# A change to a kernel

A Trainium2 kernel in Tile for eight cores. Each change is traced through the code before it is run; then its result is given, and at the end why.

## The reference

~~~python
import jax, jax.numpy as jnp
from jax import lax
import numpy as np
D_MODEL = 2048
BATCH = 1
SEQ = 256
DEPTH = 1
D_POOL = D_MODEL // 2
POOL_WINDOWS = (2, 4, 8, 16)
POOL_GROUPS = len(POOL_WINDOWS)
POOL_GW = D_POOL // POOL_GROUPS
D_HGRN = D_MODEL // 2
HGRN_HEAD_DIM = 128
HGRN_HEADS = D_HGRN // HGRN_HEAD_DIM
CHUNK = 64
D_IN = D_POOL + 4 * D_HGRN + 2 * D_MODEL
D_FF = ((8 * D_MODEL // 3 + 127) // 128) * 128
CONV_WIDTH = 3
PLE_DIM = 256
EPS = 1e-6
kernel_name = "hybrid_pool_hgrn2_gated_block"
def rms_norm(x, w):
    xf = x.astype(jnp.float32)
    y = xf * lax.rsqrt(jnp.mean(xf * xf, axis=-1, keepdims=True) + EPS)
    return (y * w.astype(jnp.float32)).astype(x.dtype)
def multiscale_pool(u, w_mix, scale):
    B, S, _ = u.shape
    uf = u.astype(jnp.float32)
    cs0 = jnp.concatenate([jnp.zeros((B, 1, D_POOL), jnp.float32), jnp.cumsum(uf, axis=1)], axis=1)
    pos = jnp.arange(1, S + 1, dtype=jnp.float32)
    outs = []
    for g, w in enumerate(POOL_WINDOWS):
        c0 = cs0[..., g * POOL_GW:(g + 1) * POOL_GW]
        upper = c0[:, 1:]
        lower = jnp.concatenate([jnp.zeros((B, w - 1, POOL_GW), jnp.float32), c0[:, :S - w + 1]], axis=1)
        cnt = jnp.minimum(pos, float(w))[None, :, None]
        outs.append((upper - lower) / cnt)
    pooled = jnp.stack(outs, axis=2)
    d = (pooled - uf.reshape(B, S, POOL_GROUPS, POOL_GW)).astype(u.dtype)
    y = jnp.einsum('bsgc,gcd->bsgd', d, w_mix).reshape(B, S, D_POOL)
    return y * scale
def hgrn2(q, f_logit, inp, g, lb, norm_w):
    B, S, _ = q.shape
    H, Dh, C = HGRN_HEADS, HGRN_HEAD_DIM, CHUNK
    N = S // C
    f32 = jnp.float32
    lbf = lb.astype(f32)
    fl = f_logit.astype(f32)
    f = lbf + (1.0 - lbf) * jax.nn.sigmoid(fl)
    log_f = jnp.log(f)
    k = (1.0 - lbf) * jax.nn.sigmoid(-fl)
    def to_chunks(t):
        t = t.astype(f32).reshape(B, N, C, H, Dh)
        return jnp.transpose(t, (1, 0, 3, 2, 4))
    qc, kc, vc = to_chunks(q), to_chunks(k), to_chunks(inp)
    bc = jnp.cumsum(to_chunks(log_f), axis=-2)
    mask = jnp.tril(jnp.ones((C, C), dtype=bool))[:, :, None]
    def step(state, xs):
        q_, k_, v_, b_ = xs
        o_inter = jnp.einsum('bhtk,bhkv->bhtv', q_ * jnp.exp(b_), state)
        diff = b_[:, :, :, None, :] - b_[:, :, None, :, :]
        decay = jnp.exp(jnp.where(mask, diff, -jnp.inf))
        scores = jnp.einsum('bhtk,bhtsk,bhsk->bhts', q_, decay, k_)
        o = o_inter + jnp.einsum('bhts,bhsv->bhtv', scores, v_)
        b_last = b_[:, :, -1:, :]
        new_state = jnp.exp(b_last[:, :, 0, :])[..., None] * state + \
            jnp.einsum('bhsk,bhsv->bhkv', k_ * jnp.exp(b_last - b_), v_)
        return new_state, o
    state0 = jnp.zeros((B, H, Dh, Dh), f32)
    _, o = lax.scan(step, state0, (qc, kc, vc, bc))
    o = jnp.transpose(o, (1, 0, 3, 2, 4)).reshape(B, S, H, Dh)
    o = o * lax.rsqrt(jnp.mean(o * o, axis=-1, keepdims=True) + EPS)
    o = o * norm_w.astype(f32).reshape(H, Dh)
    o = o.reshape(B, S, D_HGRN) * jax.nn.silu(g.astype(f32))
    return o.astype(q.dtype)
def causal_depthwise_conv(z, w, b):
    S = z.shape[1]
    zp = jnp.pad(z, ((0, 0), (CONV_WIDTH - 1, 0), (0, 0)))
    y = b
    for j in range(CONV_WIDTH):
        y = y + w[j] * zp[:, j:j + S]
    return y
def setup_float32(seed: int = 0) -> dict:
    key = jax.random.key(0)
    ks = jax.random.split(key, 24)
    f32 = jnp.float32
    def nrm(k, shape, scale):
        return jax.random.normal(k, shape, f32) * scale
    L = DEPTH
    return {
        "x": nrm(ks[0], (BATCH, SEQ, D_MODEL), 1.0),
        "p": nrm(ks[1], (DEPTH, BATCH, SEQ, PLE_DIM), 1.0),
        "ln_mix_w": 1.0 + nrm(ks[2], (L, D_MODEL), 0.02),
        "w_in": nrm(ks[3], (L, D_MODEL, D_IN), D_MODEL ** -0.5),
        "pool_mix_w": nrm(ks[4], (L, POOL_GROUPS, POOL_GW, POOL_GW), POOL_GW ** -0.5),
        "pool_scale": 1.0 + nrm(ks[5], (L, D_POOL), 0.02),
        "hgrn_lb_logits": nrm(ks[6], (DEPTH + 1, D_HGRN), 0.1),
        "hgrn_norm_w": 1.0 + nrm(ks[7], (L, D_HGRN), 0.02),
        "w_branch_a": nrm(ks[8], (L, D_POOL, D_MODEL), D_POOL ** -0.5),
        "w_branch_b": nrm(ks[9], (L, D_HGRN, D_MODEL), D_HGRN ** -0.5),
        "w_out": nrm(ks[10], (L, D_MODEL, D_MODEL), D_MODEL ** -0.5),
        "ln_ffn_w": 1.0 + nrm(ks[11], (L, D_MODEL), 0.02),
        "w_up": nrm(ks[12], (L, D_MODEL, 2 * D_FF), D_MODEL ** -0.5),
        "conv_w": nrm(ks[13], (L, CONV_WIDTH, 2 * D_FF), CONV_WIDTH ** -0.5),
        "conv_b": nrm(ks[14], (L, 2 * D_FF), 0.01),
        "w_down": nrm(ks[15], (L, D_FF, D_MODEL), D_FF ** -0.5),
        "ln_ple_w": 1.0 + nrm(ks[16], (L, D_MODEL), 0.02),
        "w_ple_gate": nrm(ks[17], (L, D_MODEL, D_MODEL), D_MODEL ** -0.5),
        "w_ple": nrm(ks[18], (L, PLE_DIM, D_MODEL), PLE_DIM ** -0.5),
        "ln_final_w": 1.0 + nrm(ks[19], (D_MODEL,), 0.02),
    }
def reference_float32(x, p, ln_mix_w, w_in, pool_mix_w, pool_scale, hgrn_lb_logits, hgrn_norm_w,
              w_branch_a, w_branch_b, w_out, ln_ffn_w, w_up, conv_w, conv_b, w_down,
              ln_ple_w, w_ple_gate, w_ple, ln_final_w):
    lb_all = jnp.cumsum(jax.nn.softmax(hgrn_lb_logits.astype(jnp.float32), axis=0), axis=0)
    split_idx = [D_POOL + j * D_HGRN for j in range(5)] + [D_POOL + 4 * D_HGRN + D_MODEL]
    for i in range(DEPTH):
        h = rms_norm(x, ln_mix_w[i])
        proj = h @ w_in[i]
        u_pool, q, f_logit, inp, g, gate_a, gate_b = jnp.split(proj, split_idx, axis=-1)
        y_a = multiscale_pool(u_pool, pool_mix_w[i], pool_scale[i]) @ w_branch_a[i]
        y_b = hgrn2(q, f_logit, inp, g, lb_all[i], hgrn_norm_w[i]) @ w_branch_b[i]
        merged = jax.nn.sigmoid(gate_a) * y_a + jax.nn.sigmoid(gate_b) * y_b
        x = x + merged @ w_out[i]
        h2 = rms_norm(x, ln_ffn_w[i])
        u = causal_depthwise_conv(h2 @ w_up[i], conv_w[i], conv_b[i])
        u_gate, u_val = jnp.split(u, 2, axis=-1)
        x = x + (jax.nn.silu(u_gate) * u_val) @ w_down[i]
        h3 = rms_norm(x, ln_ple_w[i])
        x = x + jax.nn.sigmoid(h3 @ w_ple_gate[i]) * (p[i] @ w_ple[i])
    return rms_norm(x, ln_final_w)
_drawn_inputs = setup_float32
def setup_float32(seed=0):
    import zlib
    import numpy as np
    out = dict(_drawn_inputs(seed))
    spreads = {}
    factors = {'ln_mix_w': 3.473,
     'pool_scale': 59.1,
     'hgrn_norm_w': 78.232,
     'ln_ffn_w': 14.316,
     'conv_b': 27.988,
     'ln_ple_w': 200.0,
     'ln_final_w': 24.504,
     'w_ple_gate': 22.832,
     'p': 8.0,
     'w_ple': 8.0}
    for name, (base, spread) in spreads.items():
        noise = np.random.default_rng([zlib.crc32(name.encode()), seed]).standard_normal(out[name].shape)
        drawn = base * np.exp(spread * noise) if base else spread * noise
        out[name] = __import__('jax').numpy.asarray(drawn.astype(out[name].dtype))
    for name, factor in factors.items():
        out[name] = (out[name] * factor).astype(out[name].dtype)
    return out
def setup_inputs():
    return {k: jnp.asarray(v).astype(jnp.bfloat16) for k, v in setup_float32(0).items()}
def reference(**inputs):
    out = reference_float32(**{k: v.astype(jnp.float32) for k, v in inputs.items()})
    return jax.tree.map(lambda v: v.astype(jnp.bfloat16), out)
~~~

## The kernel

This version passes the check below.

~~~python
from concourse import mybir
import concourse.bass as bass
from concourse.alu_op_type import AluOpType as ALU
from concourse.masks import make_identity
AF = mybir.ActivationFunctionType
ET = mybir.EngineType
BF = mybir.dt.bfloat16
F32 = mybir.dt.float32
I32 = mybir.dt.int32
U8 = mybir.dt.uint8
R3 = ("core_a", "core_b", "hbm")
GROUPS = [list(range(8))]
EPS = 1e-6
FC = 688
def input_shard_spec():
    return {
        "pool_mix_w": (None, ("core_a", "core_b"), None, "hbm"),
        "pool_scale": (None, R3),
        "hgrn_lb_logits": (None, R3),
        "hgrn_norm_w": (None, R3),
        "w_branch_a": (None, None, R3),
        "w_branch_b": (None, None, R3),
        "w_out": (None, None, R3),
        "ln_ffn_w": (None, R3),
        "w_down": (None, None, R3),
        "ln_ple_w": (None, R3),
        "w_ple_gate": (None, None, R3),
        "w_ple": (None, None, R3),
        "ln_final_w": (R3,),
    }
def kernel(tc, ins, outs):
    nc = tc.nc
    with (
        tc.sbuf_pool(name="sb", bufs=1) as sb,
        tc.sbuf_pool(name="rot", bufs=2) as rot,
        tc.psum_pool(name="pm", bufs=4) as pm,
        tc.psum_pool(name="pt", bufs=2) as pt,
    ):
        ag1 = [sb.tile([128, 8, 256], BF, name=f"ag1{i}") for i in range(2)]
        ag2 = [sb.tile([128, 8, 136], F32, name=f"ag2{h}") for h in range(2)]
        ag3 = [sb.tile([128, 8, 136], F32, name=f"ag3{h}") for h in range(2)]
        ag4 = ag1 + [sb.tile([128, 8, 256], BF, name=f"ag4{j}") for j in range(2, 6)]
        recvs = [*ag1, *ag2, *ag3, *ag4[2:]]
        with (
            tc.manual_schedule(engines={ET.PE, ET.Activation, ET.DVE, ET.Pool, ET.SP}),
            tc.collective(replica_groups=GROUPS, shared_outs=[t[:] for t in recvs], sems=16) as cc,
        ):
            body(tc, nc, ins, outs[0], sb, rot, pm, pt, cc, ag1, ag2, ag3, ag4)
def body(tc, nc, ins, out, sb, rot, pm, pt, cc, ag1, ag2, ag3, ag4):
    V, S, G, T, SP = nc.vector, nc.scalar, nc.gpsimd, nc.tensor, nc.sync
    ag5, ag6 = ag2, ag3
    XY = mybir.AxisListType.XY
    def psum(shape, dt=F32):
        return pm.tile(shape, dt, name="mm", tag="mm")
    def plv(shape, dt=F32):
        return pm.tile(shape, dt, name="lv", tag="lv", bufs=2)
    def ptr(shape, dt=BF):
        return pt.tile(shape, dt, name="tr", tag="tr")
    def b16(t):
        return t[:].bitcast(BF)
    def kx(ag, k):
        return b16(ag)[:, k // 2, (k % 2) * 128:(k % 2) * 128 + 128]
    sems = iter(cc.sems)
    tick = sb.tile([1, 8], F32, name="tick")
    def gather(dst, src):
        s = next(sems)
        cc.remote_dma_broadcast_einops(dst, src, remote_sem=s, repeat="R p f -> S p R f")
        cc.wait_inc(s, 16, acquire=[dst])
        return G.memset(tick[:], 0.0)
    wq = []
    smalls = []
    def wload(o, i, depth=4, after=()):
        d = SP.dma_start(out=o, in_=i)
        if len(wq) >= depth:
            tc.add_manual_dep(
                d.ins, wq[-depth].ins.name,
                mybir.DependencyInfo(mybir.DependencyClass.Sync, mybir.DependencyReason.DATA),
                reason="keep the load queue short")
        for t in after:
            tc.add_manual_dep(
                d.ins, t.ins.name,
                mybir.DependencyInfo(mybir.DependencyClass.Sync, mybir.DependencyReason.DATA),
                reason="exchanges first")
        wq.append(d)
        if smalls:
            o, i = smalls.pop(0)
            SP.dma_start(out=o, in_=i)
    def warm(n):
        pw_ = plv([128, 256])
        for _ in range(n):
            T.matmul(pw_[:], wrm[:, 0:128], wrm[:], start=True, stop=True)
    H = [slice(0, 128), slice(128, 256)]
    ti = sb.tile([128, 128], I32, name="ti", tag="gl")
    si = sb.tile([128, 128], I32, name="si", tag="tg")
    G.iota(ti[:], pattern=[[1, 128]], base=0, channel_multiplier=0)
    G.iota(si[:], pattern=[[0, 128]], base=0, channel_multiplier=1)
    xt = [sb.tile([128, 2048], BF, name=f"xt{h}", tag=f"xt{h}") for h in range(2)]
    for h in range(2):
        for q in range(2):
            wload(xt[h][:, q * 1024:(q + 1) * 1024], ins["x"][0, H[h], q * 1024:(q + 1) * 1024])
    vrow = sb.tile([16, 128], BF, name="vrow")
    S.dma_start(out=vrow[:], in_=ins["ln_mix_w"][0, :].rearrange("(k p) -> k p", p=128))
    lbrow = sb.tile([2, 128], BF, name="lbrow")
    smalls.append((lbrow[:], ins["hgrn_lb_logits"][:, :]))
    pid = SP.partition_id()
    win = ins["w_in"]
    def sect(name, base, width, pieces):
        t = sb.tile([128, 16, width], BF, name=name, tag=name)
        n = 16 // pieces
        for i in range(pieces):
            wload(t[:, i * n:(i + 1) * n, :],
                  win[0, i * n * 128:(i + 1) * n * 128, bass.ds(base, width)].rearrange("(k p) n -> p k n", p=128))
        return t
    def rows(t, src, pieces, *after):
        n = t.shape[1] // pieces
        for i in range(pieces):
            wload(t[:, i * n:(i + 1) * n, :], src[i * n * 128:(i + 1) * n * 128, :].rearrange("(k p) n -> p k n", p=128), after=after)
    w_f = sect("w_f", pid * 128 + 2048, 128, 4)
    w_u = sect("w_u", (pid // 2) * 256, 256, 4)
    vrow2 = sb.tile([6, 128], BF, name="vrow2")
    smalls.append((vrow2[4:5, :], ins["hgrn_norm_w"][:, :]))
    smalls.append((vrow2[5:6, :], ins["pool_scale"][:, :]))
    smalls.append((vrow2[0:2, :], ins["ln_ffn_w"][0, :].rearrange("(k p) -> k p", p=128)))
    smalls.append((vrow2[2:4, :], ins["ln_ple_w"][0, :].rearrange("(k p) -> k p", p=128)))
    w_q = sect("w_q", pid * 128 + 1024, 128, 4)
    wmix = sb.tile([128, 2, 128], BF, name="wmix")
    wload(wmix[:], ins["pool_mix_w"][0, 0].rearrange("(k p) n -> p k n", p=128))
    w_ga = sect("w_ga", pid * 256 + 5120, 256, 4)
    w_i = sect("w_i", pid * 128 + 3072, 128, 4)
    w_g = sect("w_g", pid * 128 + 4096, 128, 4)
    w_gb = sect("w_gb", pid * 256 + 7168, 256, 4)
    wbb = sb.tile([128, 8, 256], BF, name="wbb", tag="wbb")
    rows(wbb, ins["w_branch_b"][0], 2)
    wba = sb.tile([128, 8, 256], BF, name="wba", tag="wba")
    rows(wba, ins["w_branch_a"][0], 2)
    wo = sb.tile([128, 16, 256], BF, name="wo")
    rows(wo[:, 0:8], ins["w_out"][0, 0:1024, :], 2)
    wrm = sb.tile([128, 256], BF, name="wrm")
    V.memset(wrm[:], 0.0)
    warm(12)
    ident = sb.tile([128, 128], BF, name="ident")
    make_identity(nc, ident[:])
    nhalf = sb.tile([128, 2], F32, name="nhalf")
    G.memset(nhalf[:], -0.5)
    t16 = sb.tile([128, 16], F32, name="t16")
    G.iota(t16[:], pattern=[[1, 16]], base=1, channel_multiplier=0, allow_small_or_imprecise_dtypes=True)
    V.tensor_tensor(ti[:], ti[:], si[:], op=ALU.bitwise_xor)
    xr = sb.tile([128, 128], F32, name="xr")
    V.tensor_copy(xr[:], ti[:])
    G.affine_select(out=xr[:], in_=xr[:], pattern=[[1, 128]], compare_op=ALU.is_ge, fill=-1.0, base=0, channel_multiplier=-1)
    identf = sb.tile([128, 128], F32, name="identf")
    make_identity(nc, identf[:])
    onesf = sb.tile([128, 128], F32, name="onesf")
    G.memset(onesf[:], 1.0)
    onec = sb.tile([128, 1], BF, name="onec")
    G.memset(onec[:], 1.0)
    oneb = sb.tile([1, 128], BF, name="oneb")
    G.memset(oneb[:], 1.0)
    crow = sb.tile([24, 2, 128], BF, name="crow")
    G.memset(crow[:], 0.0)
    sd = sb.tile([128, 256], F32, name="sd", tag="sd")
    G.memset(sd[:], 1.0)
    Ssb = sb.tile([128, 2, 128], BF, name="Ssb")
    G.memset(Ssb[:], 0.0)
    msk = {}
    for L in (0, 1, 2, 4, 8, 16, 32, 64):
        m = sb.tile([128, 128], U8, name=f"msk{L}")
        V.tensor_scalar(out=m[:], in0=xr[:], scalar1=float(L), scalar2=None, op0=ALU.is_ge)
        msk[L] = m
    ss = sb.tile([128, 2, 2], F32, name="ss")
    sqd = sb.tile([128, 1024], BF, name="sqd", tag="sqd")
    for h, kk in ((0, 0), (0, 1), (1, 0)):
        S.activation(sqd[:], xt[h][:, kk * 1024:(kk + 1) * 1024], AF.Square, accum_out=ss[:, h, kk:kk + 1])
    vec = sb.tile([128, 26], F32, name="vec")
    lbv = sb.tile([128, 2], F32, name="lbv")
    hT = sb.tile([128, 16, 256], BF, name="hT", tag="hT")
    rs = sb.tile([128, 2], F32, name="rs")
    rsh = sb.tile([128, 2], F32, name="rsh")
    rb1 = sb.tile([128, 256], F32, name="rb1", tag="rb1")
    def pow_rs(dst, ssum, scale, w=1):
        V.tensor_scalar(out=ssum, in0=ssum, scalar1=scale, scalar2=EPS, op0=ALU.mult, op1=ALU.add)
        G.tensor_tensor(dst, ssum, nhalf[:, 0:w], op=ALU.pow)
    def spread_diag(col):
        dg = rot.tile([128, 128], F32, name="dg")
        V.tensor_scalar(out=dg[:], in0=identf[:], scalar1=col, scalar2=None, op0=ALU.mult)
        return dg
    def spread(rb, h, col, dg=None):
        dg = spread_diag(col) if dg is None else dg
        pr = plv([128, 128])
        T.matmul(pr[:], onesf[:], dg[:], start=True, stop=True)
        S.activation(rb[:, H[h]], pr[:], AF.Copy)
    sst = sb.tile([128, 2], F32, name="sst")
    bm = sb.tile([128, 4, 272], BF, name="bm", tag="bm")
    for g in range(4):
        G.memset(bm[:, g, 0:256], 0.5 ** (g + 1))
    G.affine_select(out=bm[:, :, 0:256], in_=bm[:, :, 0:256], pattern=[[0, 4], [1, 256]], compare_op=ALU.is_ge, fill=0.0, base=0, channel_multiplier=-1)
    for g in range(4):
        wn = 2 << g
        o = bm[:, g, 0:256]
        G.affine_select(out=o, in_=o, pattern=[[-1, 256]], compare_op=ALU.is_ge, fill=0.0, base=wn - 1, channel_multiplier=1)
        G.affine_select(out=o, in_=o, pattern=[[1, 256]], compare_op=ALU.not_equal, fill=1.0 / wn - 1.0, base=0, channel_multiplier=-1)
    sqd2 = sb.tile([128, 1024], BF, name="sqd2", tag="sqd2")
    for h in range(2):
        for kk in range(2):
            p = ptr([128, 8, 128]) if h == 0 else psum([128, 8, 128], BF)
            for k in range(8):
                T.transpose(p[:, k, :], xt[h][:, (kk * 8 + k) * 128:(kk * 8 + k + 1) * 128], ident[:])
            if h + kk == 0:
                pv = plv([128, 16], BF)
                T.transpose(pv[:], vrow[:], ident[0:16, 0:16])
                V.tensor_copy(vec[:, 0:16], pv[:])
            ks = kk * 8
            V.tensor_tensor(hT[:, ks:ks + 6, H[h]], p[:, 0:6, :], vec[:, ks:ks + 6].unsqueeze(2).to_broadcast([128, 6, 128]), op=ALU.mult)
            for k in range(6, 8):
                S.activation(hT[:, ks + k, H[h]], p[:, k, :], AF.Copy, scale=vec[:, ks + k:ks + k + 1])
    V.scalar_tensor_tensor(sqd2[:], xt[1][:, 1024:2048], 1.0, xt[1][:, 1024:2048], op0=ALU.mult, op1=ALU.mult, accum_out=ss[:, 1, 1:2])
    V.tensor_tensor(sst[:], ss[:, :, 0], ss[:, :, 1], op=ALU.add)
    pow_rs(rs[:], sst[:], 1.0 / 2048, 2)
    plb = plv([128, 2], BF)
    T.transpose(plb[:], lbrow[:], ident[0:2, 0:2])
    V.tensor_copy(lbv[:], plb[:])
    lbd = sb.tile([128, 1], F32, name="lbd")
    V.tensor_sub(lbd[:], lbv[:, 0:1], lbv[:, 1:2])
    lbt = sb.tile([128, 1], F32, name="lbt")
    S.activation(lbt[:], lbd[:], AF.Tanh, scale=0.5)
    c1 = sb.tile([128, 3], F32, name="c1")
    V.tensor_scalar(out=c1[:, 0:1], in0=lbt[:], scalar1=-0.25, scalar2=0.25, op0=ALU.mult, op1=ALU.add)
    V.tensor_scalar(out=c1[:, 1:2], in0=lbt[:], scalar1=0.25, scalar2=-0.25, op0=ALU.mult, op1=ALU.add)
    V.tensor_scalar(out=c1[:, 2:3], in0=lbt[:], scalar1=0.25, scalar2=0.75, op0=ALU.mult, op1=ALU.add)
    dgs = [spread_diag(rs[:, h:h + 1]) for h in range(2)]
    V.tensor_scalar(out=rsh[:], in0=rs[:], scalar1=0.5, scalar2=None, op0=ALU.mult)
    cinv = sb.tile([128, 4, 16], F32, name="cinv")
    for g in range(4):
        V.tensor_scalar(out=cinv[:, g, :], in0=t16[:], scalar1=float(2 << g), scalar2=None, op0=ALU.min)
    V.reciprocal(cinv[:], cinv[:])
    G.affine_select(out=cinv[:], in_=cinv[:], pattern=[[0, 4], [1, 16]], compare_op=ALU.is_ge, fill=0.0, base=0, channel_multiplier=-1)
    for g in range(4):
        o = cinv[:, g, :]
        G.affine_select(out=o, in_=o, pattern=[[-1, 16]], compare_op=ALU.is_ge, fill=0.0, base=(2 << g) - 1, channel_multiplier=1)
    opid = G.partition_id()
    xo = sb.tile([128, 2, 256], BF, name="xo")
    for h in range(2):
        G.tensor_copy(xo[:, h, :], xt[h][:, bass.ds(opid * 256, 256)])
    def proj(w, c0, o, ks=range(16)):
        for k in ks:
            T.matmul(o, w[:, k, c0:c0 + 128], hT[:, k, :], start=(k == 0), stop=(k == 15))
    def projt(w, o, h, ks=range(16)):
        for k in ks:
            T.matmul(o, hT[:, k, H[h]], w[:, k, :], start=(k == 0), stop=(k == 15))
    p_f = psum([128, 256])
    proj(w_f, 0, p_f[:])
    ut = sb.tile([128, 2, 256], BF, name="ut")
    p_u = psum([128, 2, 256])
    for kk in range(4):
        for h in range(2):
            for k in range(kk * 4, kk * 4 + 4):
                T.matmul(p_u[:, h, :], hT[:, k, H[h]], w_u[:, k, :], start=(h == 0 and k == 0), stop=(h == 1 and k == 15))
    for h in range(2):
        spread(rb1, h, None, dgs[h])
    fl = sb.tile([128, 256], F32, name="fl")
    V.tensor_tensor(fl[:], p_f[:], rb1[:], op=ALU.mult)
    th = sb.tile([128, 256], F32, name="th", tag="th")
    S.activation(th[:], fl[:], AF.Tanh, scale=0.5)
    pd = sb.tile([128, 256], F32, name="pd")
    V.tensor_scalar(out=pd[:], in0=th[:], scalar1=c1[:, 0:1], scalar2=c1[:, 2:3], op0=ALU.mult, op1=ALU.add)
    kb = sb.tile([128, 256], BF, name="kb")
    V.tensor_scalar(out=kb[:], in0=th[:], scalar1=c1[:, 1:2], scalar2=c1[:, 0:1], op0=ALU.mult, op1=ALU.add)
    p_q = psum([128, 256])
    proj(w_q, 0, p_q[:])
    qb = sb.tile([128, 256], BF, name="qb")
    V.tensor_tensor(qb[:], p_q[:], rb1[:], op=ALU.mult)
    def half(t, L, h):
        return t[:].rearrange("p (b h l) -> p b h l", h=2, l=L)[:, :, h, :]
    S01 = sb.tile([128, 128], BF, name="S01")
    abs_ = {}
    tots = {}
    def level_tot(L):
        tots[L] = sb.tile([128, 128 // L], F32, name=f"tot{L}")
        S.activation(tots[L][:].unsqueeze(2), half(pd, L, 1)[:, :, L - 1:L], AF.Copy)
    def level_prep(L):
        ab = sb.tile([128, 256], BF, name=f"ab{L}")
        V.tensor_tensor(half(ab, L, 1), half(qb, L, 1), half(pd, L, 1), op=ALU.mult)
        G.tensor_tensor(half(ab, L, 0), half(kb, L, 0), half(sd, L, 0), op=ALU.mult)
        if L < 128:
            nb = 128 // L
            V.tensor_tensor(half(pd, L, 1), half(pd, L, 1), half(pd, L, 0)[:, :, L - 1:L].to_broadcast([128, nb, L]), op=ALU.mult)
            G.tensor_tensor(half(sd, L, 0), half(sd, L, 0), tots[L][:].unsqueeze(2).to_broadcast([128, nb, L]), op=ALU.mult)
            if L < 64:
                level_tot(2 * L)
        abs_[L] = ab
    def level_mm(L):
        lhs, rhs = (kb, qb) if L == 0 else (abs_[L], abs_[L])
        if L < 128:
            ps = plv([128, 2, 128])
            for i in range(2):
                T.matmul(ps[:, i, :], lhs[:, H[i]], rhs[:, H[i]], start=True, stop=True)
            V.copy_predicated(Ssb[:], msk[L][:].unsqueeze(1).to_broadcast([128, 2, 128]), ps[:])
        else:
            ps = plv([128, 128])
            T.matmul(ps[:], lhs[:, H[0]], rhs[:, H[1]], start=True, stop=True)
            S.activation(S01[:], ps[:], AF.Copy)
    for h in range(2):
        S.activation(ut[:, h, :], p_u[:, h, :], AF.Copy, scale=rs[:, h:h + 1])
    vt = sb.tile([128, 2, 128], BF, name="vt")
    p_ig = [psum([128, 2, 128]) for _ in range(2)]
    def i_mm(h):
        projt(w_i, p_ig[h][:, 0, :], h)
        S.activation(vt[:, h, :], p_ig[h][:, 0, :], AF.Copy, scale=rs[:, h:h + 1])
    gl = sb.tile([128, 2, 128], F32, name="gl", tag="gl")
    tg = sb.tile([128, 2, 128], F32, name="tg", tag="tg")
    def g_mm(h):
        projt(w_g, p_ig[h][:, 1, :], h)
        S.activation(gl[:, h, :], p_ig[h][:, 1, :], AF.Copy, scale=rs[:, h:h + 1])
        S.activation(tg[:, h, :], p_ig[h][:, 1, :], AF.Tanh, scale=rsh[:, h:h + 1])
    p_d = psum([128, 2, 256])
    db = sb.tile([128, 2, 256], BF, name="db")
    pay1 = sb.tile([128, 2, 256], BF, name="pay1")
    pga = psum([128, 2, 256])
    def pool_mm():
        for ct in range(2):
            cs = H[ct]
            T.matmul(p_d[:, ct, 0:16], ut[:, 0, cs], bsel[:, 256:272], start=True, stop=True)
            T.matmul(p_d[:, ct, 16:128], ut[:, 0, cs], bsel[:, 16:128], start=True, stop=True)
            T.matmul(p_d[:, ct, 128:256], ut[:, 0, cs], bsel[:, 128:256], start=True, stop=False)
            T.matmul(p_d[:, ct, 128:256], ut[:, 1, cs], bsel[:, 0:128], start=False, stop=True)
        S.activation(db[:], p_d[:], AF.Copy)
    def mix_mm():
        p_y = psum([128, 256])
        for k in range(2):
            T.matmul(p_y[:], wmix[:, k, :], db[:, k, :], start=(k == 0), stop=(k == 1))
        S.activation(pay1[:, 0, :], p_y[:], AF.Copy, scale=vec[:, 21:22])
    bsel = sb.tile([128, 272], BF, name="bsel")
    gpid = V.partition_id()
    gi = gpid // 2
    def vec2():
        pv2 = ptr([128, 6])
        T.transpose(pv2[:], vrow2[:], ident[0:6, 0:6])
        S.activation(vec[:, 16:22], pv2[:], AF.Copy)
        V.tensor_tensor(bm[:, :, 256:272], cinv[:], identf[:, 0:16].unsqueeze(1).to_broadcast([128, 4, 16]), op=ALU.subtract)
        V.tensor_copy(bsel[:], bm[:, bass.ds(gi, 1), :].squeeze(1))
    def ga_mm(q, cts=(0, 1)):
        for ct in cts:
            for k in range(q * 4, q * 4 + 4):
                T.matmul(pga[:, ct, :], w_ga[:, k, H[ct]], hT[:, k, :], start=(ct == 0 and k == 0), stop=(ct == 1 and k == 15))
    ga_mm(0, (0,))
    fill = [[vec2, lambda: ga_mm(0, (1,)), lambda: ga_mm(1, (0,))], [lambda: ga_mm(1, (1,)), lambda: ga_mm(2, (0,))], [pool_mm, lambda: ga_mm(2, (1,))],
            [mix_mm, lambda: ga_mm(3)], [lambda: i_mm(0)], [lambda: i_mm(1)], [lambda: g_mm(0)], [], [lambda: g_mm(1)]]
    level_tot(1)
    level_prep(1)
    for L in (0, 1, 2, 4, 8, 16, 32, 64, 128):
        if 0 < 2 * L <= 128 and L:
            level_prep(2 * L)
        level_mm(L)
        for f in fill.pop(0):
            f()
        if L == 8:
            gather(ag1[0][:], pay1[:, 0, :])
    gs = sb.tile([128, 2, 128], F32, name="gs", tag="gs")
    V.scalar_tensor_tensor(gs[:], tg[:], 1.0, gl[:], op0=ALU.add, op1=ALU.mult)
    p_o = psum([128, 2, 128])
    T.matmul(p_o[:, 0, :], Ssb[:, 0, :], vt[:, 0, :], start=True, stop=True)
    T.matmul(p_o[:, 1, :], Ssb[:, 1, :], vt[:, 1, :], start=True, stop=False)
    T.matmul(p_o[:, 1, :], S01[:], vt[:, 0, :], start=False, stop=True)
    oss = sb.tile([128, 2], F32, name="oss")
    osq = sb.tile([128, 2, 128], F32, name="osq", tag="osq")
    for i in range(2):
        S.activation(osq[:, i, :], p_o[:, i, :], AF.Square, accum_out=oss[:, i:i + 1])
    ors = sb.tile([128, 2], F32, name="ors")
    pow_rs(ors[:], oss[:], 1.0 / 128, 2)
    yb = sb.tile([128, 2, 128], BF, name="yb")
    for i in range(2):
        V.scalar_tensor_tensor(yb[:, i, :], p_o[:, i, :], ors[:, i:i + 1], gs[:, i, :], op0=ALU.mult, op1=ALU.mult)
    pgb = psum([128, 2, 256])
    proj(w_gb, 0, pgb[:, 0, :])
    p_yb = ptr([128, 2, 128])
    for i in range(2):
        T.transpose(p_yb[:, i, :], yb[:, i, :], ident[:])
    V.tensor_scalar(out=pay1[:, 1, :], in0=p_yb[:].rearrange("p a b -> p (a b)"), scalar1=vec[:, 20:21], scalar2=0.5, op0=ALU.mult, op1=ALU.mult)
    t1 = gather(ag1[1][:], pay1[:, 1, :])
    for j in range(4):
        src = (ins["conv_w"][0, j:j + 1, :] if j < 3 else ins["conv_b"][0:1, :]).rearrange("a (s c) -> a s c", s=2)
        smalls.append((crow[5 * j:5 * j + 5, :, :], src[0, :, bass.ds(pid * FC, 640)].rearrange("s (k p) -> k s p", p=128)))
    for a, n, src in ((20, 3, ins["conv_w"][0]), (23, 1, ins["conv_b"])):
        smalls.append((crow[a:a + n, 0, :].rearrange("a (s c) -> a s c", s=2)[:, :, 0:48],
                       src.rearrange("a (s c) -> a s c", s=2)[:, :, bass.ds(pid * FC + 640, 48)]))
    rows(wo[:, 8:16], ins["w_out"][0, 1024:2048, :], 2, t1)
    proj(w_gb, 128, pgb[:, 1, :])
    tgate = []
    for pg in (pga, pgb):
        t = sb.tile([128, 2, 256], F32, name=f"tgate{len(tgate)}")
        V.tensor_tensor(t[:], pg[:], rb1[:].unsqueeze(1).to_broadcast([128, 2, 256]), op=ALU.mult)
        S.activation(t[:], t[:], AF.Tanh, scale=0.5)
        tgate.append(t)
    p_x = ptr([128, 2, 256])
    for ct in range(2):
        for h in range(2):
            T.transpose(p_x[:, ct, H[h]], xo[:, h, H[ct]], ident[:])
    x1 = sb.tile([128, 2, 256], F32, name="x1")
    S.activation(x1[:], p_x[:], AF.Copy)
    wup = ins["w_up"]
    gcol, vcol = pid * FC, pid * FC + 5504
    w_u1 = [sb.tile([128, 4, 2, 384], BF, name=f"w_u1{i}", tag=("w_u10", "w_u11", "w_u", "w_ga")[i]) for i in range(4)]
    w_u2 = [sb.tile([128, 4, 2, 304], BF, name=f"w_u2{i}", tag=("xt0", "xt1", "w_u22", "w_u23")[i]) for i in range(4)]
    pin = sb.tile([128, 2, 256], BF, name="pin")
    wload(pin[:], ins["p"][0, 0].rearrange("(t p) n -> p t n", p=128))
    wp = sb.tile([128, 2, 256], BF, name="wp", tag="osq")
    wload(wp[:], ins["w_ple"][0].rearrange("(k p) n -> p k n", p=128))
    fw = sb.tile([1, 256], BF, name="fw")
    wload(fw[:], ins["ln_final_w"][:].unsqueeze(0))
    ul = []
    for t, n, o in ((w_u1, 384, 0), (w_u2, 304, 384)):
        for s, b in ((0, gcol), (1, vcol)):
            for i in range(4):
                ul.append((t[i][:, :, s, :], wup[0, i * 512:(i + 1) * 512, bass.ds(b + o, n)].rearrange("(k p) n -> p k n", p=128)))
    def uload(n, *after):
        for _ in range(n):
            wload(*ul.pop(0), after=after)
    uload(1)
    for h in range(2):
        pay2 = sb.tile([128, 256], BF, name=f"pay2{h}")
        for ct in range(2):
            pb = psum([128, 2, 128])
            m = rot.tile([128, 2, 128], F32, name="m", tag="u0")
            for i, (w, j) in enumerate(((wbb, 1), (wba, 0))):
                for r in range(8):
                    T.matmul(pb[:, i, :], w[:, r, H[ct]], ag1[j][:, r, H[h]], start=(r == 0), stop=(r == 7))
            for i, j in ((0, 1), (1, 0)):
                V.scalar_tensor_tensor(m[:, i, :], tgate[j][:, ct, H[h]], 1.0, pb[:, i, :], op0=ALU.add, op1=ALU.mult)
            V.tensor_tensor(pay2[:, H[ct]], m[:, 0, :], m[:, 1, :], op=ALU.add)
        t2 = gather(b16(ag2[h])[:, :, 0:256], pay2[:])
    uload(2, t2)
    p_p = ptr([128, 2, 256])
    for ct in range(2):
        for h in range(2):
            T.transpose(p_p[:, ct, H[h]], pin[:, h, H[ct]], ident[:])
    pT = sb.tile([128, 2, 256], BF, name="pT", tag="tg")
    S.activation(pT[:], p_p[:], AF.Copy)
    pw = sb.tile([128, 2, 256], F32, name="pw", tag="bm")
    fwb = sb.tile([128, 256], F32, name="fwb", tag="gl")
    cv = sb.tile([128, 2, 4, 6], F32, name="cv")
    def ple_mm():
        p_c = ptr([128, 2, 24])
        for s in range(2):
            T.transpose(p_c[:, s, :], crow[:, s, :], ident[0:24, 0:24])
        S.activation(cv[:, :, :, 0:5], p_c[:, :, 0:20].rearrange("p s (a b) -> p s a b", a=4), AF.Copy)
        S.activation(cv[:, :, :, 5:6], p_c[:, :, 20:24].unsqueeze(3), AF.Copy)
        p_w = plv([128, 2, 256])
        for h in range(2):
            for k in range(2):
                T.matmul(p_w[:, h, :], pT[:, k, H[h]], wp[:, k, :], start=(k == 0), stop=(k == 1))
        S.activation(pw[:], p_w[:], AF.Copy, scale=0.5)
        p_fw = plv([128, 256])
        T.matmul(p_fw[:], oneb[:], fw[:], start=True, stop=True)
        S.activation(fwb[:], p_fw[:], AF.Copy)
    def norm_payload(h, x, wcol, name, mms, psums):
        pay = sb.tile([128, 136], F32, name=f"{name}{h}")
        sq = rot.tile([128, 2, 128], BF, name="sq")
        for ct in range(2):
            mms[ct]()
            V.scalar_tensor_tensor(x[:, ct, H[h]], psums[ct][:], 0.5, x[:, ct, H[h]], op0=ALU.mult, op1=ALU.add)
            S.activation(sq[:, ct, :], x[:, ct, H[h]], AF.Square)
            V.tensor_scalar(out=b16(pay)[:, ct * 128:(ct + 1) * 128], in0=x[:, ct, H[h]], scalar1=vec[:, wcol + ct:wcol + ct + 1], scalar2=None, op0=ALU.mult)
        mms[2]()
        pq = plv([128, 1])
        for ct in range(2):
            T.matmul(pq[:], sq[:, ct, :], onec[:], start=(ct == 0), stop=(ct == 1))
        V.tensor_copy(pay[:, 128:136], pq[:].to_broadcast([128, 8]))
        return pay
    def col_rstd(ag, name, n=1):
        ssq = rot.tile([128, 1], F32, name="ssq")
        V.tensor_reduce(out=ssq[:], in_=ag[:, :, 128:128 + n], axis=XY, op=ALU.add)
        rc = sb.tile([128, 1], F32, name=name)
        pow_rs(rc[:], ssq[:], 1.0 / 2048)
        return rc
    rb3 = sb.tile([128, 256], F32, name="rb3", tag="rb1")
    pos = [[psum([128, 128]) for _ in range(2)] for _ in range(2)]
    def out_mm(h, ct):
        for k in range(16):
            T.matmul(pos[h][ct][:], wo[:, k, H[ct]], kx(ag2[h], k), start=(k == 0), stop=(k == 15))
    pay3 = norm_payload(0, x1, 16, "pay3", (lambda: out_mm(0, 0), lambda: out_mm(0, 1), lambda: out_mm(1, 0)), pos[0])
    t3 = gather(ag3[0][:], pay3[:])
    uload(1, t3)
    pay3 = norm_payload(1, x1, 16, "pay3", (lambda: None, lambda: out_mm(1, 1), ple_mm), pos[1])
    t3 = gather(ag3[1][:], pay3[:])
    uload(len(ul), t3)
    wd = []
    wdv = ins["w_down"][0].rearrange("(r c) n -> c r n", c=FC)
    for j in range(6):
        n = 128 if j < 5 else 48
        t = sb.tile([128, 8, 256], BF, name=f"wd{j}", tag=("w_f", "w_q", "w_i", "w_g", "hT", "wd5")[j])
        for i in range(2):
            wload(t[0:n, i * 4:(i + 1) * 4], wdv[j * 128:j * 128 + n, i * 4:(i + 1) * 4], 3)
        wd.append(t)
    zt = [sb.tile([128, 258], F32, name=f"z{i}") for i in range(4)]
    for z in zt:
        V.memset(z[:, 0:2], 0.0)
    w_ur = sb.tile([128, 16, 112], BF, name="w_ur")
    V.memset(w_ur[:, :, 48:64], 0.0)
    nz = [0]
    def up(lhs, pz, hs=(0, 1)):
        for h in hs:
            for k in range(16):
                T.matmul(pz[:, H[h]], lhs(k), kx(ag3[h], k), start=(k == 0), stop=(k == 15))
    def conv(pz, m, s, ct, post=None):
        z = zt[nz[0] % 4]
        nz[0] += 1
        V.tensor_tensor(z[0:m, 2:258], pz[0:m, :], rb3[0:m, :], op=ALU.mult)
        if post:
            post()
        u = rot.tile([128, 256], F32, name=f"u{nz[0] % 2}")
        S.activation(u[0:m, :], z[0:m, 2:258], AF.Identity, scale=cv[0:m, s, 2, ct:ct + 1], bias=cv[0:m, s, 3, ct:ct + 1])
        V.scalar_tensor_tensor(u[0:m, :], z[0:m, 1:257], cv[0:m, s, 1, ct:ct + 1], u[0:m, :], op0=ALU.mult, op1=ALU.add)
        V.scalar_tensor_tensor(u[0:m, :], z[0:m, 0:256], cv[0:m, s, 0, ct:ct + 1], u[0:m, :], op0=ALU.mult, op1=ALU.add)
        return u
    sgs = {}
    def silu2(j, ug, m):
        sg = sb.tile([128, 256], F32, name=f"sgk{j}", tag=f"sgk{(0, 1, 2, 0, 1, 2)[j]}")
        sgs[j] = sg
        S.activation(sg[0:m, :], ug, AF.Tanh, scale=0.5)
        return lambda: V.scalar_tensor_tensor(sg[0:m, :], sg[0:m, :], 1.0, ug, op0=ALU.add, op1=ALU.mult)
    def glu(j, uv, m):
        pay4 = sb.tile([128, 256], BF, name=f"pay4{j}")
        def post():
            V.tensor_tensor(pay4[0:m, :], sgs[j][0:m, :], uv, op=ALU.mult)
            return gather(ag4[j][0:m], pay4[0:m, :])
        return post
    def wcol(j, s):
        if j < 3:
            return lambda k: w_u1[k // 4][:, k % 4, s, j * 128:(j + 1) * 128]
        return lambda k: w_u2[k // 4][:, k % 4, s, (j - 3) * 128:(j - 2) * 128]
    post = None
    pzs = [psum([128, 256]) for _ in range(2)]
    for h in range(2):
        for j in range(2):
            up(wcol(j, 0), pzs[j], (h,))
        spread(rb3, h, col_rstd(ag3[h], f"rc3{h}")[:])
    for st in ("g0", "g1", "g2", "v0", "v1", "v2", "g3", "g4", "v3", "r5", "v4"):
        j, kind = int(st[1]), st[0]
        pz = pzs[j] if st in ("g0", "g1") else psum([128, 256])
        if kind == "r":
            up(lambda k: w_ur[:, k, :], pz[0:112])
        elif st not in ("g0", "g1"):
            up(wcol(j, "gv".index(kind)), pz)
        if kind == "r":
            u = conv(pz, 112, 0, 5, post)
            silu2(5, u[0:48, :], 48)()
            post = glu(5, u[64:112, :], 48)
        elif kind == "g":
            u = conv(pz, 128, 0, j, post)
            post = silu2(j, u[:], 128)
        else:
            u = conv(pz, 128, 1, j, post)
            post = glu(j, u[:], 128)
        if st == "v2":
            for i in range(4):
                for s in range(2):
                    G.tensor_copy(w_ur[:, i * 4:i * 4 + 4, s * 64:s * 64 + 48], w_u2[i][:, :, s, 256:304])
    t4 = post()
    wg = [sb.tile([128, 8, 256], BF, name=f"wg{i}", tag=("wba", "wbb")[i]) for i in range(2)]
    for i in range(2):
        rows(wg[i], ins["w_ple_gate"][0, i * 1024:(i + 1) * 1024, :], 2, t4)
    UNITS = (0, 1, 2, 3, 5, 4)
    x2 = x1
    pdn = {}
    def down(h, ct, js=UNITS):
        if (h, ct) not in pdn:
            pdn[h, ct] = psum([128, 128]) if h == 0 else ptr([128, 128], F32)
        for j in js:
            n = 128 if j < 5 else 48
            for r in range(8):
                T.matmul(pdn[h, ct][:], wd[j][0:n, r, H[ct]], ag4[j][0:n, r, H[h]], start=(j == 0 and r == 0), stop=(j == 4 and r == 7))
    x2t = sb.tile([128, 2, 256], F32, name="x2t", tag="sqd")
    def finish_down(h, first, mid):
        pay5 = norm_payload(h, x2, 18, "pay5", (first, lambda: down(h, 1, LATE), mid), [pdn[h, 0], pdn[h, 1]])
        gather(ag5[h][:], pay5[:])
    def x2_tok(h):
        p2 = plv([128, 256])
        for ct in range(2):
            T.matmul(p2[:, H[ct]], x2[:, ct, H[h]], identf[:], start=True, stop=True)
        S.activation(x2t[:, h, :], p2[:], AF.Copy)
    pgs = {}
    def gate_mm(h, ks=range(16)):
        if h not in pgs:
            pgs[h] = psum([128, 256])
        for k in ks:
            T.matmul(pgs[h][:], kx(ag5[h], k), wg[k // 8][:, k % 8, :], start=(k == 0), stop=(k == 15))
    rchs = {}
    def gate_rc(h):
        rc = col_rstd(ag5[h], f"rc5{h}")
        rch = sb.tile([128, 1], F32, name=f"rch{h}")
        V.tensor_scalar(out=rch[:], in0=rc[:], scalar1=0.5, scalar2=None, op0=ALU.mult)
        rchs[h] = rch
    pay6 = [sb.tile([128, 136], F32, name=f"pay6{h}") for h in range(2)]
    for h in range(2):
        G.memset(pay6[h][:, 130:136], 0.0)
    def gate_post(h):
        tl = rot.tile([128, 256], F32, name="tl", tag="sg")
        x3 = rot.tile([128, 256], F32, name="x3", tag="u0")
        for c in H:
            S.activation(tl[:, c], pgs[h][:, c], AF.Tanh, scale=rchs[h][:])
        for c in H:
            V.scalar_tensor_tensor(tl[:, c], tl[:, c], 1.0, pw[:, h, c], op0=ALU.add, op1=ALU.mult)
        for i, c in enumerate(H):
            V.tensor_tensor(x3[:, c], tl[:, c], x2t[:, h, c], op=ALU.add)
            S.activation(tl[:, c], x3[:, c], AF.Square, accum_out=pay6[h][:, 128 + i:129 + i])
        for c in H:
            V.tensor_tensor(b16(pay6[h])[:, c], x3[:, c], fwb[:, c], op=ALU.mult)
    def final(h):
        rc = col_rstd(ag6[h], f"rc6{h}", 2)
        ot = sb.tile([128, 8, 256], BF, name=f"ot{h}", tag=("w_u22", "w_u23")[h])
        for a, b, e in ((0, 2, V), (2, 4, V), (6, 8, S), (4, 6, V)):
            if e is V:
                V.tensor_scalar(out=ot[:, a:b, :], in0=b16(ag6[h])[:, a:b, 0:256], scalar1=rc[:], scalar2=None, op0=ALU.mult)
            else:
                S.activation(ot[:, a:b, :], b16(ag6[h])[:, a:b, 0:256], AF.Copy, scale=rc[:])
            SP.dma_start(out=out[0, H[h], a * 256:b * 256], in_=ot[:, a:b, :].rearrange("p a b -> p (a b)"))
    EARLY, LATE = UNITS[:3], UNITS[3:]
    for h in range(2):
        for ct in range(2):
            down(h, ct, EARLY)
    finish_down(0, lambda: down(0, 0, LATE), lambda: down(1, 0, LATE))
    finish_down(1, lambda: None, lambda: warm(5))
    gate_rc(0)
    x2_tok(0)
    x2_tok(1)
    gate_mm(0)
    warm(3)
    gate_rc(1)
    gate_post(0)
    gather(ag6[0][:], pay6[0][:])
    gate_mm(1)
    gate_post(1)
    gather(ag6[1][:], pay6[1][:])
    final(0)
    final(1)
~~~

## The check

Each version is built for the chip and then run in the instruction-level simulator with its race detector on. The run must end, and the outputs must be finite and agree with the reference within bounds. A version can fail by a data race, a semaphore race, a deadlock, NaN or inf, wrong values, a read of memory that it has not written, or a refusal by the build. The simulator fills memory that was never written with NaN and refuses most reads of bytes that still belong to an earlier tile. Tile gives a tile its slot at its first write; tiles of one tag take their slots in the order in which the code first writes them, while other ready work may be reordered; a deadlock over slots is found when the kernel is built. The race detector takes semaphore waits and drains, with what follows from them, as order. Queue order serves between TensorE's matmuls and transposes, except in the row-tile case below; on another engine it does not order a compute instruction's write after an earlier compute instruction's read, whatever the distance. It also counts as data races, when nothing orders them, two engines on one PSUM bank and 32-partition quadrant, reads included; two matmuls from different row tiles of one tiling mode into one bank and quadrant; and two Pool instructions in which different Q7 cores both read or both write the same 16 partitions, the cores being counted from each operand's start partition. A wait on an engine's compute instruction covers its earlier compute instructions. Most reads of SBUF or PSUM bytes last written under another tensor's name are refused, padding included.

## Change 1, to the kernel above

~~~diff
--- before.py
+++ after.py
@@ -115,8 +115,8 @@
         n = t.shape[1] // pieces
         for i in range(pieces):
             wload(t[:, i * n:(i + 1) * n, :], src[i * n * 128:(i + 1) * n * 128, :].rearrange("(k p) n -> p k n", p=128), after=after)
+    w_u = sect("w_u", (pid // 2) * 256, 256, 4)
     w_f = sect("w_f", pid * 128 + 2048, 128, 4)
-    w_u = sect("w_u", (pid // 2) * 256, 256, 4)
     vrow2 = sb.tile([6, 128], BF, name="vrow2")
     smalls.append((vrow2[4:5, :], ins["hgrn_norm_w"][:, :]))
     smalls.append((vrow2[5:6, :], ins["pool_scale"][:, :]))
@@ -134,7 +134,6 @@
     wba = sb.tile([128, 8, 256], BF, name="wba", tag="wba")
     rows(wba, ins["w_branch_a"][0], 2)
     wo = sb.tile([128, 16, 256], BF, name="wo")
-    rows(wo[:, 0:8], ins["w_out"][0, 0:1024, :], 2)
     wrm = sb.tile([128, 256], BF, name="wrm")
     V.memset(wrm[:], 0.0)
     warm(12)
@@ -247,14 +246,14 @@
     def projt(w, o, h, ks=range(16)):
         for k in ks:
             T.matmul(o, hT[:, k, H[h]], w[:, k, :], start=(k == 0), stop=(k == 15))
-    p_f = psum([128, 256])
-    proj(w_f, 0, p_f[:])
     ut = sb.tile([128, 2, 256], BF, name="ut")
     p_u = psum([128, 2, 256])
     for kk in range(4):
         for h in range(2):
             for k in range(kk * 4, kk * 4 + 4):
                 T.matmul(p_u[:, h, :], hT[:, k, H[h]], w_u[:, k, :], start=(h == 0 and k == 0), stop=(h == 1 and k == 15))
+    p_f = psum([128, 256])
+    proj(w_f, 0, p_f[:])
     for h in range(2):
         spread(rb1, h, None, dgs[h])
     fl = sb.tile([128, 256], F32, name="fl")
@@ -377,13 +376,7 @@
         T.transpose(p_yb[:, i, :], yb[:, i, :], ident[:])
     V.tensor_scalar(out=pay1[:, 1, :], in0=p_yb[:].rearrange("p a b -> p (a b)"), scalar1=vec[:, 20:21], scalar2=0.5, op0=ALU.mult, op1=ALU.mult)
     t1 = gather(ag1[1][:], pay1[:, 1, :])
-    for j in range(4):
-        src = (ins["conv_w"][0, j:j + 1, :] if j < 3 else ins["conv_b"][0:1, :]).rearrange("a (s c) -> a s c", s=2)
-        smalls.append((crow[5 * j:5 * j + 5, :, :], src[0, :, bass.ds(pid * FC, 640)].rearrange("s (k p) -> k s p", p=128)))
-    for a, n, src in ((20, 3, ins["conv_w"][0]), (23, 1, ins["conv_b"])):
-        smalls.append((crow[a:a + n, 0, :].rearrange("a (s c) -> a s c", s=2)[:, :, 0:48],
-                       src.rearrange("a (s c) -> a s c", s=2)[:, :, bass.ds(pid * FC + 640, 48)]))
-    rows(wo[:, 8:16], ins["w_out"][0, 1024:2048, :], 2, t1)
+    rows(wo, ins["w_out"][0], 4, t1)
     proj(w_gb, 128, pgb[:, 1, :])
     tgate = []
     for pg in (pga, pgb):
@@ -401,12 +394,6 @@
     gcol, vcol = pid * FC, pid * FC + 5504
     w_u1 = [sb.tile([128, 4, 2, 384], BF, name=f"w_u1{i}", tag=("w_u10", "w_u11", "w_u", "w_ga")[i]) for i in range(4)]
     w_u2 = [sb.tile([128, 4, 2, 304], BF, name=f"w_u2{i}", tag=("xt0", "xt1", "w_u22", "w_u23")[i]) for i in range(4)]
-    pin = sb.tile([128, 2, 256], BF, name="pin")
-    wload(pin[:], ins["p"][0, 0].rearrange("(t p) n -> p t n", p=128))
-    wp = sb.tile([128, 2, 256], BF, name="wp", tag="osq")
-    wload(wp[:], ins["w_ple"][0].rearrange("(k p) n -> p k n", p=128))
-    fw = sb.tile([1, 256], BF, name="fw")
-    wload(fw[:], ins["ln_final_w"][:].unsqueeze(0))
     ul = []
     for t, n, o in ((w_u1, 384, 0), (w_u2, 304, 384)):
         for s, b in ((0, gcol), (1, vcol)):
@@ -415,7 +402,12 @@
     def uload(n, *after):
         for _ in range(n):
             wload(*ul.pop(0), after=after)
-    uload(1)
+    for j in range(4):
+        src = (ins["conv_w"][0, j:j + 1, :] if j < 3 else ins["conv_b"][0:1, :]).rearrange("a (s c) -> a s c", s=2)
+        smalls.append((crow[5 * j:5 * j + 5, :, :], src[0, :, bass.ds(pid * FC, 640)].rearrange("s (k p) -> k s p", p=128)))
+    for a, n, src in ((20, 3, ins["conv_w"][0]), (23, 1, ins["conv_b"])):
+        smalls.append((crow[a:a + n, 0, :].rearrange("a (s c) -> a s c", s=2)[:, :, 0:48],
+                       src.rearrange("a (s c) -> a s c", s=2)[:, :, bass.ds(pid * FC + 640, 48)]))
     for h in range(2):
         pay2 = sb.tile([128, 256], BF, name=f"pay2{h}")
         for ct in range(2):
@@ -428,30 +420,14 @@
                 V.scalar_tensor_tensor(m[:, i, :], tgate[j][:, ct, H[h]], 1.0, pb[:, i, :], op0=ALU.add, op1=ALU.mult)
             V.tensor_tensor(pay2[:, H[ct]], m[:, 0, :], m[:, 1, :], op=ALU.add)
         t2 = gather(b16(ag2[h])[:, :, 0:256], pay2[:])
-    uload(2, t2)
-    p_p = ptr([128, 2, 256])
-    for ct in range(2):
-        for h in range(2):
-            T.transpose(p_p[:, ct, H[h]], pin[:, h, H[ct]], ident[:])
-    pT = sb.tile([128, 2, 256], BF, name="pT", tag="tg")
-    S.activation(pT[:], p_p[:], AF.Copy)
-    pw = sb.tile([128, 2, 256], F32, name="pw", tag="bm")
-    fwb = sb.tile([128, 256], F32, name="fwb", tag="gl")
+        uload(1 + h, t2)
     cv = sb.tile([128, 2, 4, 6], F32, name="cv")
-    def ple_mm():
+    def conv_mm():
         p_c = ptr([128, 2, 24])
         for s in range(2):
             T.transpose(p_c[:, s, :], crow[:, s, :], ident[0:24, 0:24])
         S.activation(cv[:, :, :, 0:5], p_c[:, :, 0:20].rearrange("p s (a b) -> p s a b", a=4), AF.Copy)
         S.activation(cv[:, :, :, 5:6], p_c[:, :, 20:24].unsqueeze(3), AF.Copy)
-        p_w = plv([128, 2, 256])
-        for h in range(2):
-            for k in range(2):
-                T.matmul(p_w[:, h, :], pT[:, k, H[h]], wp[:, k, :], start=(k == 0), stop=(k == 1))
-        S.activation(pw[:], p_w[:], AF.Copy, scale=0.5)
-        p_fw = plv([128, 256])
-        T.matmul(p_fw[:], oneb[:], fw[:], start=True, stop=True)
-        S.activation(fwb[:], p_fw[:], AF.Copy)
     def norm_payload(h, x, wcol, name, mms, psums):
         pay = sb.tile([128, 136], F32, name=f"{name}{h}")
         sq = rot.tile([128, 2, 128], BF, name="sq")
@@ -480,7 +456,7 @@
     pay3 = norm_payload(0, x1, 16, "pay3", (lambda: out_mm(0, 0), lambda: out_mm(0, 1), lambda: out_mm(1, 0)), pos[0])
     t3 = gather(ag3[0][:], pay3[:])
     uload(1, t3)
-    pay3 = norm_payload(1, x1, 16, "pay3", (lambda: None, lambda: out_mm(1, 1), ple_mm), pos[1])
+    pay3 = norm_payload(1, x1, 16, "pay3", (lambda: None, lambda: out_mm(1, 1), lambda: None), pos[1])
     t3 = gather(ag3[1][:], pay3[:])
     uload(len(ul), t3)
     wd = []
@@ -533,6 +509,8 @@
     for h in range(2):
         for j in range(2):
             up(wcol(j, 0), pzs[j], (h,))
+        if h == 1:
+            conv_mm()
         spread(rb3, h, col_rstd(ag3[h], f"rc3{h}")[:])
     for st in ("g0", "g1", "g2", "v0", "v1", "v2", "g3", "g4", "v3", "r5", "v4"):
         j, kind = int(st[1]), st[0]
@@ -556,10 +534,33 @@
                 for s in range(2):
                     G.tensor_copy(w_ur[:, i * 4:i * 4 + 4, s * 64:s * 64 + 48], w_u2[i][:, :, s, 256:304])
     t4 = post()
+    pin = sb.tile([128, 2, 256], BF, name="pin")
+    wload(pin[:], ins["p"][0, 0].rearrange("(t p) n -> p t n", p=128))
+    wp = sb.tile([128, 2, 256], BF, name="wp", tag="osq")
+    wload(wp[:], ins["w_ple"][0].rearrange("(k p) n -> p k n", p=128))
+    fw = sb.tile([1, 256], BF, name="fw")
+    wload(fw[:], ins["ln_final_w"][:].unsqueeze(0))
     wg = [sb.tile([128, 8, 256], BF, name=f"wg{i}", tag=("wba", "wbb")[i]) for i in range(2)]
     for i in range(2):
         rows(wg[i], ins["w_ple_gate"][0, i * 1024:(i + 1) * 1024, :], 2, t4)
     UNITS = (0, 1, 2, 3, 5, 4)
+    pT = sb.tile([128, 2, 256], BF, name="pT", tag="tg")
+    pw = sb.tile([128, 2, 256], F32, name="pw", tag="bm")
+    fwb = sb.tile([128, 256], F32, name="fwb", tag="gl")
+    def ple_mm():
+        p_p = plv([128, 2, 256], BF)
+        for ct in range(2):
+            for h in range(2):
+                T.transpose(p_p[:, ct, H[h]], pin[:, h, H[ct]], ident[:])
+        S.activation(pT[:], p_p[:], AF.Copy)
+        p_w = plv([128, 2, 256])
+        for h in range(2):
+            for k in range(2):
+                T.matmul(p_w[:, h, :], pT[:, k, H[h]], wp[:, k, :], start=(k == 0), stop=(k == 1))
+        S.activation(pw[:], p_w[:], AF.Copy, scale=0.5)
+        p_fw = plv([128, 256])
+        T.matmul(p_fw[:], oneb[:], fw[:], start=True, stop=True)
+        S.activation(fwb[:], p_fw[:], AF.Copy)
     x2 = x1
     pdn = {}
     def down(h, ct, js=UNITS):
@@ -621,6 +622,7 @@
     finish_down(0, lambda: down(0, 0, LATE), lambda: down(1, 0, LATE))
     finish_down(1, lambda: None, lambda: warm(5))
     gate_rc(0)
+    ple_mm()
     x2_tok(0)
     x2_tok(1)
     gate_mm(0)
~~~

### Trace

1. Hunks in order.
(a) `w_u` is loaded before `w_f`; tags `w_u` and `w_f` keep their sizes.
(b) The early `rows(wo[:, 0:8], ...)` goes.
(c) The `p_u` matmuls now precede the `p_f` matmuls; both use tag `mm`.
(d) The six `crow` entries leave this place, and `rows(wo, ins["w_out"][0], 4, t1)` loads all of `wo`.
(e) `pin`, `wp`, `fw` leave their early place, and `uload(1)` goes.
(f) The six `crow` entries are appended before the `pay2` loop.
(g) `uload(1 + h, t2)` runs inside the loop; the `pin` transposes and the tiles `pT`, `pw`, `fwb` leave; `ple_mm` shrinks to `conv_mm`.
(h) A no-op replaces `ple_mm` in the second `norm_payload`.
(i) `conv_mm()` runs after the h=1 `up` calls and before `spread`.
(j) After `t4`, `pin`, `wp`, `fw` are loaded and a new `ple_mm` takes `plv` for the transposes.
(k) `ple_mm()` is called after `gate_rc(0)`.

2. (a) `smalls` is popped once per `wload`. After the four `xt` loads it holds only the `lbrow` entry, so the first `w_u` piece pops it. The four `vrow2` entries are appended before `w_q`, whose four pieces pop all four. Both remain ahead of their readers, the `plb` transpose and `vec2`. `w_f` and `w_u` have distinct tags, so their order changes no slot. This closes on the count of `wload` calls.

3. (b, d) Is all of `wo` written? `n = t.shape[1] // pieces` gives 16 // 4 = 4. For i=0 the destination is `wo[:, 0:4]` from rows 0:512, for i=1 it is 4:8 from 512:1024, and for i=3 it is 12:16 from 1536:2048. Those are the pieces of the former two calls. Each waits for `t1`, the Pool memset that follows `wait_inc` of the second gather. That gather needs `pay1[:, 1, :]`, which rests on `w_g`, `w_i`, `Ssb` and `vec`, none of them loaded after `wo` on SP. The `wbb` and `wba` loads are ahead on the queue. No cycle forms, and `out_mm` reads `wo` only later.

4. (c) Four `mm` slots. The h=1 transposes take two, `p_u` the third, `p_f` the fourth, and `p_q` reuses a transpose slot once `hT` has been produced. `p_f` is released by `V.tensor_tensor(fl[:], p_f[:], ...)`, `p_u` by the two `ut` activations. Does any reader of `p_u` wait on something PE does only after needing that slot? `ut` needs only `p_u` and `rs`. On the ScalarE queue ahead of it stand the `rb1` copies and `th`, which need `dgs` and `p_f`, both produced before `p_q`. `pga` can take the other transpose slot. `p_d`, `p_y` and both `p_ig` follow as before with `p_u` and `p_f` exchanged. The accumulation flags of `p_u` are unchanged: `start` at h=0, k=0 and `stop` at h=1, k=15. With one start in the bank, the h=1 columns find cleared bits and overwrite, as the Trainium skill's PSUM page describes. The bank is not shared with `p_f`.

5. (f, g) Are the six `crow` entries popped before `conv_mm`? `ul` has 2·2·4 = 16 entries. The h=0 trip loads 1 (entry 1), h=1 loads 2 (entries 2 and 3), `uload(1, t3)` pops entry 4, and `uload(len(ul), t3)` makes 12 loads, of which the first two pop entries 5 and 6. All six DMAs are written before the `conv_mm` call, so the transposes get their dependency on them. Nothing else enters `smalls` in between. The memset of `crow` remains far earlier, covering the untouched columns 48:64 of rows 20 to 23.

6. (g) `ul`, `uload`, `wup` and `pid` are defined above the loop, and `t2` is assigned on the line above its use. The first load now waits for the h=0 gather. Could SP waiting there block the h=1 gather? The h=1 payload needs `wbb`, `wba`, `ag1` and `tgate`; no load behind SP's wait feeds it. `w_u1[2]` takes tag `w_u`, released after `p_u`; `w_u1[3]` takes `w_ga`, released after `ga_mm(3)`. `w_u2[0]` and `[1]` take `xt0` and `xt1`, whose last readers are the `xo` copies. All precede.

7. (g, h) Does the no-op leave a reader without its writer? `mms[2]()` returns nothing that is used. `cv` was produced there; its first reader is now `conv` in the `st` loop, after both h trips. `pw` and `fwb` are first read in `gate_post(0)`.

8. (i) PE order on the h=1 trip: `up` of g0 and g1, two `p_c` transposes, then the `spread` matmul. The transposes wait for `crow` entries 5 and 6, which on SP sit behind the second `t3`. `up` for h=1 already needs that gather's data. Load 5 goes to `w_u1[0]`, s=1, and depends on load 1 at depth 4. No path leads from `spread` back to these loads, so PE is not caught in a loop. `p_c` comes from `ptr`, whose two slots were last held by `p_yb` and `p_x`, read by VectorE and ScalarE; both reads come before. Its two `cv` copies follow the rb3 h=0 copy on ScalarE, and conv's readers on ScalarE and VectorE get their waits from the tile dependencies. `cv[..., 0:5]` and `5:6` together cover every column that `conv` reads.

9. Next `ptr` use: `pdn[1, 0]` and `pdn[1, 1]`, after `p_c` was read. Two slots suffice, and the new `ple_mm` takes none of them.

10. (j) Slots of the moved tiles. `wp` on tag `osq` follows `osq`, last touched by the Square activations; `pT` on `tg` follows `si` and `tg`, the latter read by `gs`; `fwb` on `gl` follows `ti` and `gl`; `pw` on `bm` follows `bm`, last read by the `bsel` copy. None of these tags has another user, and sizes are unchanged. Could SP stall? `pin` stands behind the `wd` loads, whose tags `w_f`, `w_q`, `w_i`, `w_g`, `hT` were freed before the exchanges; `wg` waits for `t4` and needs `wba`/`wbb` free, which the `pay2` loop ensures. No later PE work is a condition for them.

11. (j, k) `p_p = plv([128, 2, 256], BF)` holds 1024 bytes in one bank. Transposes write BF from BF `pin`, in unit-stride runs of 128 starting on 4-byte boundaries, where the Trainium skill's PSUM page has each element land at its own address. `pT` is copied by ScalarE. `lv` has two slots, with order `warm` tile, `pq`, `p_p`, `p_w`, `p_fw`, `x2_tok` twice: `p_w` takes the other slot after `pq` is copied to `pay`, `p_fw` waits for `pT`, and so on, `p_p` and those after it each released by a ScalarE copy issued before the next claim. For `p_w` each h column half starts its own group, and the h=0 group is finished when the h=1 start clears bits, so no partial sum is lost. Indices and the 0.5 factor match the removed code.

12. `gate_post(0)` follows `ple_mm` by program order and dependency: `pw[:, h, c]` and `fwb[:, c]` are fully written. `fw`, `wp` and `pin` are each loaded whole before that call.

13. No fault was found. The riskiest new access is `conv_mm` reading `crow`, whose last two loads are popped only by `uload(len(ul), t3)`, which precedes it; the count in step 5 closes it. The forecast is a pass with unchanged values.

Verdict before the run: it passes the check (chance of passing: 92 in 100).

### Result

The version passed the check.

## Why change 1 passed

A near version gave wrong values:

~~~text
AssertionError: relative error 1.874681e-01 > 2e-2
assert 0.18746811114646075 < 0.02
~~~

From that version to this one:

~~~diff
--- before.py
+++ after.py
@@ -457,5 +457,5 @@
     t3 = gather(ag3[0][:], pay3[:])
     uload(1, t3)
-    pay3 = norm_payload(1, x1, 16, "pay3", (lambda: None, lambda: out_mm(1, 1), conv_mm), pos[1])
+    pay3 = norm_payload(1, x1, 16, "pay3", (lambda: None, lambda: out_mm(1, 1), lambda: None), pos[1])
     t3 = gather(ag3[1][:], pay3[:])
     uload(len(ul), t3)
@@ -510,4 +510,6 @@
         for j in range(2):
             up(wcol(j, 0), pzs[j], (h,))
+        if h == 1:
+            conv_mm()
         spread(rb3, h, col_rstd(ag3[h], f"rc3{h}")[:])
     for st in ("g0", "g1", "g2", "v0", "v1", "v2", "g3", "g4", "v3", "r5", "v4"):
~~~

The fragile place is `conv_mm`, because `crow` is filled only as a side effect: `wload` issues one `smalls` entry per call. Six entries are queued before the `pay2` loop. The loop's `uload(1 + h, t2)` makes 1 + 2 loads and `uload(1, t3)` one more, so four are popped. Entries 5 and 6, rows 20 to 22 and row 23, are popped by the first two of the twelve loads in `uload(len(ul), t3)`. The passing version calls `conv_mm()` under `if h == 1:`, after that line, so all six DMAs are written before the transposes and Tile orders them.

The near version hands `conv_mm` to the second `norm_payload`, before `uload(len(ul), t3)`. Rows 20 to 23 then still hold `G.memset(crow[:], 0.0)`. Tile tracks accesses in the order written, so the later DMAs cannot serve the earlier read. `cv[:, :, :, 5:6]` becomes zero, and unit 5, the last 48 channels of each half on every core, contributes nothing to `down`. The memset makes this finite, which fits `relative error 1.874681e-01 > 2e-2`.

The kernel before the change made the same transposes at that early call, inside `ple_mm`, but was protected: two `wo` loads, `pin`, `wp`, `fw` and `uload(1)` popped all six beforehand. The deciding rule comes from the code.

On a chip. No chip run of this version is shown, and a pass in the simulator leaves that open.

The trace in hindsight. The forecast was right, and steps 5 and 8 decided it: 1 + 2 + 1 loads pop four entries, the next twelve pop the rest, and `conv_mm` stands after them. Step 13 named that very access, and the near run confirms it. Step 10 is false in one clause: tags "were freed before the exchanges". `proj(w_gb, 128, pgb[:, 1, :])` reads `hT` after both `ag1` gathers are issued, and `i_mm(1)` and both `g_mm` calls read `w_i` and `w_g` after the `L == 8` gather. The true closure is that these reads are issued before the `wd` loads and need none of them. Step 6 is false where it says that the first load "now waits for the h=0 gather": `cc.wait_inc` as called here only declares the count and holds no engine, and the memset returned as `t2` writes `tick`, which is not in `acquire`. The load is tied to that memset and not to the arrival of the gathered data; the step's conclusion, that SP does not block the h=1 gather, stands. The passing build and run settle the doubts about tag slots and stalls on SP raised in steps 4, 6, 8, 10 and 11.

To carry over. When loads or their users move in a kernel that issues queued small DMAs one per large load, count the pops written before the first reader. A buffer cleared beforehand turns a late pop into finite wrong values.
